# A change to a kernel

A Trainium2 kernel in raw Bass. Each change is traced through the code before it is run; then its result is given, and at the end why.

## The inputs

From the reference program:

~~~python
D_MODEL = 1024
BATCH = 1
SEQ = 512
DEPTH = 1
D_MIX = D_MODEL
D_A = D_MIX // 2
D_B = D_MIX - D_A
N_HEADS_A = 8
HEAD_DIM_A = D_A // N_HEADS_A
N_GROUPS_B = 8
GROUP_DIM_B = D_B // N_GROUPS_B
CHUNK = 128
CONV_WIDTH = 31
D_IN = 2 * D_A + 2 * D_B
D_FF = -(-8 * D_MODEL // (3 * 256)) * 256
N_MOD = 6
EPS = 1e-6
DEPTH_2 = 2
HEAD_DIM = 64
FOX_HEADS = 8
NSA_HEADS = 8
NSA_KV_GROUPS = 2
NSA_GROUP_SIZE = NSA_HEADS // NSA_KV_GROUPS
CMP_BLOCK = 32
CMP_STRIDE = 16
SLC_BLOCK = 64
N_SELECT = 16
WINDOW = 512
Q_BLOCK = 128
POOL_WINDOWS = (2, 4, 8, 16)
POOL_GROUP = D_MODEL // len(POOL_WINDOWS)
FFN_HIDDEN = -(-8 * D_MODEL // (3 * 256)) * 256
RMS_EPS = 1e-6
NEG_INF = -1e30
BIG = 1e30
N_EVEN = (DEPTH_2 + 1) // 2
N_ODD = DEPTH_2 // 2
MIX_WIDTH = (FOX_HEADS + NSA_HEADS) * HEAD_DIM
KV_DIM = NSA_KV_GROUPS * HEAD_DIM
IN_COLS = sum(IN_SIZES)
_drawn_inputs = setup_inputs
def setup_inputs(seed=0):
    out = dict(first_inputs(seed))
    for name, value in second_inputs(seed + 1).items():
        if name != "x":
            out[name + "_2"] = value
    return out
def setup_inputs(seed=0):
    import zlib
    import numpy as np
    out = dict(_drawn_inputs(seed))
    spreads = {}
    factors = {'b_in': 4.644, 'a_ln_g': 4.483, 'a_ln_b': 8.0, 'b_conv_b': 4.27, 'b_gn_b': 6.684}
    for name, (base, spread) in spreads.items():
        noise = np.random.default_rng([zlib.crc32(name.encode()), seed]).standard_normal(out[name].shape)
        drawn = base * np.exp(spread * noise) if base else spread * noise
        out[name] = __import__('jax').numpy.asarray(drawn.astype(out[name].dtype))
    for name, factor in factors.items():
        out[name] = (out[name] * factor).astype(out[name].dtype)
    return out
~~~

## The kernel

This version passes the check below. Parts that the changes do not touch are left out, as marked.

~~~python
from contextlib import ExitStack
import numpy as np
import concourse.bass as bass
from concourse import mybir
F32 = mybir.dt.float32
F32R = mybir.dt.float32r
ALU = mybir.AluOpType
ACT = mybir.ActivationFunctionType
P = 128
S = 512
D = 1024
C = D // P
# ... lines 13 to 19 left out
CF = FF // P
KH = CF // 2
# ... lines 22 to 34 left out
COL = {}
_at = 0
for _n, _w in _SIZES:
    COL[_n] = _at
    _at += _w
NVEC = _at
ADA_N = 8
# ... lines 42 to 46 left out
G = {"w_out": 2, "ffi0": 11, "ffo0": 4, "att5": 2, "att6": 4, "att_out": 2, "ffi1": 11, "ffo1": 4,
     "pool": 1, "ffi2": 11, "ffo2": 4}
ROUND, N0, O0 = {}, {}, {}
LAG = 3
_r, _b, _o = R_P1 + 4, 16, 2 + 16
for _n in ("w_out", "ffi0", "ffo0", "att5", "att6", "att_out", "ffi1", "ffo1", "pool", "ffi2", "ffo2"):
    ROUND[_n], N0[_n], O0[_n] = _r, _b, _o
    _r += G[_n]
    _b += 0 if _n == "pool" else 4 * G[_n]
    _o += 8 if _n == "pool" else (2 if _n.startswith("ffo") else 4) * G[_n]
def build_program(nc, xT, vec, ada_w, w_in, w_out, ffi, ffo, ln_rows, ws, bs, att_w, att_out, bf, pe, w1, w2,
                  pool_w, f2i, f2o, outT):
    ctx = ExitStack()
    with ctx:
        def sb(name, shape, dt=F32):
            return ctx.enter_context(nc.sbuf_tensor(name, shape, dt))
        def sem(name):
            return ctx.enter_context(nc.semaphore(name))
        RAW = [sb(f"raw{i}", [P, KH * P]) for i in range(4)]
        WH = [sb(f"w_hi{i}", [P, KH * P], F32R) for i in range(2)]
        WL = [sb(f"w_lo{i}", [P, KH * P], F32R) for i in range(2)]
        X = sb("x_res", [P, C, S])
# ... lines 69 to 71 left out
        HH = sb("h_hi", [P, C, S], F32R)
        with ExitStack() as sub:
            HS = sub.enter_context(nc.sbuf_tensor("h_scratch", [P, C, S], F32))
        HL = sb("h_lo", [P, C, S], F32R)
        TMP = sb("tmp", [P, 2, S])
        TMP2 = sb("tmp2", [P, 2, S])
        VEC = sb("vec_sb", [P, NVEC])
        MOD = sb("mod", [P, 64])
        GS = sb("gs", [P, 3, C])
        PG = sb("pool_gs", [P, C])
        CACT = sb("c_act", [P, C])
        IDN = sb("ident", [P, P])
# ... lines 84 to 89 stand in the diff
        PS = [ctx.enter_context(nc.psum_tensor(f"bank{i}", [P, S], F32)) for i in range(2)]
        QB = ctx.enter_context(nc.psum_tensor("bank23", [P, 2, S], F32))
        TB = ctx.enter_context(nc.psum_tensor("bank45", [P, 2, S], F32))
# ... lines 93 to 99 stand in the diff
            U = lb("u_act", [P, CA, S])
            V = lb("v_act", [P, CA, S])
            Y = lb("y_pad", [P, CA, S + TAPS])
            SIG = lb("sig", [P, S])
            CV = lb("conv", [P, CA, S])
# ... lines 105 to 115 left out
            AAC = lb("ada_acc", [P, 2, D])
# ... lines 117 to 119 left out
            AWB = lb("ada_w", [P, 4, D])
            R8 = SIG[0:GB, :]
        with ExitStack() as life:
            def lb2(name, shape, dt=F32):
                return life.enter_context(nc.sbuf_tensor(name, shape, dt))
            with ExitStack() as sub:
                W1B = sub.enter_context(nc.sbuf_tensor("w1b", [P, 2, CMPB, P], F32))
            AH = lb2("ao_hi", [P, C, S], F32R)
            AL = lb2("ao_lo", [P, C, S], F32R)
# ... lines 129 to 162 left out
        with ExitStack() as life:
            def lb3(name, shape, dt=F32):
                return life.enter_context(nc.sbuf_tensor(name, shape, dt))
            FH = lb3("hid_hi", [P, CF, S], F32R)
            FL = lb3("hid_lo", [P, CF, S], F32R)
            M = lb3("m_out", [P, C, S])
            RQ = M[:, 0, :]
            SXM, SMM = HS[:, 6, :], HS[:, 7, :]
            TXM, TMM = HS[:, 2:4, :], HS[:, 4:6, :]
            LW, LACC = (M[:, 4 * i:4 * i + 4, :].rearrange("p (r a) s -> p r (a s)", r=2) for i in range(2))
        with ExitStack() as life:
            ZT = life.enter_context(nc.sbuf_tensor("pool_z_tok", [P, TC, D], F32))
        ld = [sem(f"raw_loaded{i}") for i in range(4)]
        whi, wlo, mm = sem("w_hi_ready"), sem("w_lo_ready"), sem("block_multiplied")
        ev = [sem(f"bank{i}_evacuated") for i in range(2)]
        raw_used = sem("raw_block_used")
        ld_ada = [sem(f"ada_block_loaded{i}") for i in range(4)]
        ada_used = sem("ada_block_added")
        ld_late = [sem(f"late_ada_loaded{i}") for i in range(2)]
# ... lines 182 to 187 stand in the diff
            "const_ready", "pool_chain", "c_ready", "mod_ready"))
        store_done = sem("store_done")
        ld_small = sem("att_vectors_loaded")
        wait_held = sem("wait_held")
        x_ready = sem("x_final")
        n_ms = sem("norm_mean_square")
        n_rs = sem("norm_power")
        n_dg = sem("norm_diagonal")
        n_rb = sem("norm_broadcast")
        n_sq = sem("norm_squares")
        n_used = sem("norm_squares_summed")
        n_acc = sem("norm_running_sum")
        n_t = sem("normed_chunk")
        n_hi = sem("normed_chunk_hi")
        n_lo = sem("normed_chunk_lo")
        n_xm = sem("x_times_m")
        n_xms = sem("x_times_m_summed")
        n_mms = sem("m_squares_summed")
        n_st = sem("next_mean_square_steps")
        rq_ready = sem("token_scale_in_sbuf")
        class Norm:
            def __init__(self, count, turn, at, n_acc_):
                self.count, self.turn = count, turn
                self.sq, self.used, self.acc, self.t, self.hi, self.lo = at
                self.acc_end = at[2] + n_acc_
        kinds = (("n1", C, 1, C - 1, C, C, C), ("nb", CA, 1, CA - 1, CA, CA, CA), ("na", CA, 1, CA - 1, CA, CA, CA),
                 ("n2", C, 1, C + 1, C, C, C), ("nf", C, 1, C + 1, C, 0, 0), ("q0", C, 1, C - 1, C, C, C),
# ... lines 215 to 217 left out
        nj, at = {}, [0] * 6
# ... lines 219 to 221 left out
        def split_hi(n, par, s, kc, rnd, first=False):
# ... lines 223 to 225 left out
            nc.scalar.activation(WH[par][:, 0:kc * P], RAW[s][:, 0:kc * P], ACT.Copy).then_inc(whi, 1)
# ... lines 227 to 237 left out
        def follow(name):
            return {"w_out": (C, ROUND["ffi0"]), "ffi0": (KH, ROUND["ffo0"]), "ffo0": (C, ROUND["att5"]),
                    "att5": (C, ROUND["att6"]), "att6": (C, ROUND["att_out"]), "att_out": (C, ROUND["ffi1"]),
                    "ffi1": (KH, ROUND["ffo1"]), "ffo1": None, "ffi2": (KH, ROUND["ffo2"]), "ffo2": None}[name]
        def kc_of(name):
            return KH if name.startswith("ffo") else C
        def phase_splits(name, eng, step, evac):
            kc, nxt = kc_of(name), follow(name)
            uniform = nxt is not None and nxt[0] == kc
            def body(g, last):
                for t in range(4):
                    n = N0[name] + 4 * g + t
# ... lines 250 to 253 left out
                    elif nxt is not None:
                        step(n + 2, t % 2, t - 2, nxt[0], nxt[1])
                    evac(g, t)
            groups(eng, G[name], uniform, body)
# ... lines 258 to 261 left out
        def block(n, par, kc, hi, lo, k0, bank, start, stop, ready=None, between=None):
            pe_ = nc.tensor
            pe_.wait_ge(wlo, n + 1)
            for k in range(kc):
                if ready is not None:
                    pe_.wait_ge(n_lo, ready + k + 1)
                w_h, w_l = WH[par][:, k * P:(k + 1) * P], WL[par][:, k * P:(k + 1) * P]
                pe_.matmul(bank[:, :], w_h, hi[:, k0 + k, :], start=start and k == 0, stop=False)
                pe_.matmul(bank[:, :], w_h, lo[:, k0 + k, :], start=False, stop=False)
                last = pe_.matmul(bank[:, :], w_l, hi[:, k0 + k, :], start=False, stop=stop and k == kc - 1)
# ... lines 272 to 283 stand in the diff
                w_h, w_l = WH[t][:, k * P:(k + 1) * P], WL[t][:, k * P:(k + 1) * P]
                pe_.matmul(PS[t][:, :], w_h, HH[:, k, :], start=k == 0, stop=False)
                pe_.matmul(PS[t][:, :], w_h, HL[:, k, :], start=False, stop=False)
                return pe_.matmul(PS[t][:, :], w_l, HH[:, k, :], start=False, stop=k == C - 1)
            for step in range(C + LAG):
                if step < C:
                    if step == 0:
                        pe_.wait_ge(ev[0], O0[name] // 2)
                        pe_.wait_ge(wlo, n + 1)
                    pe_.wait_ge(n_lo, q.lo + step + 1)
# ... lines 294 to 296 left out
                if step >= LAG:
                    if step == LAG:
                        pe_.wait_ge(ev[1], O0[name] // 2)
# ... lines 300 to 304 left out
            def later(g, t):
                nc.tensor.wait_ge(ev[t % 2], O0[name] // 2 + 2 * g + t // 2)
                block(N0[name] + 4 * g + t, t % 2, C, HH, HL, 0, PS[t % 2], True, True)
            for t in (2, 3):
                later(0, t)
# ... lines 310 to 323 stand in the diff
                m = nc.tensor.matmul(NS[:, i:i + 1], ACC[:, i * P:(i + 1) * P], ONE[:, 0:1], start=True, stop=True)
            m.then_inc(n_used, 1)
        def pe_bcast(nj_, bank=None):
            nc.tensor.wait_ge(n_dg, nj_.turn)
            nc.tensor.matmul((RB if bank is None else bank)[:, :], ONE[:, :], DG, start=True, stop=True).then_inc(n_rb, 1)
        def pe_sum_cross(nj_, js):
            nc.tensor.wait_ge(n_xms, 9 * js + 9)
            nc.tensor.wait_ge(n_mms, 9 * js + 9)
            for a, acc in enumerate((SXM, SMM)):
                for i in range(TC):
                    m = nc.tensor.matmul(NS[:, 4 + 4 * a + i:5 + 4 * a + i], acc[:, i * P:(i + 1) * P], ONE[:, 0:1],
                                         start=True, stop=True)
            m.then_inc(n_used, 1)
        def pe_bcast_next(nj_):
            nc.tensor.wait_ge(n_dg, nj_.turn)
            nc.tensor.matmul(RB2[:, :], ONE[:, :], DG, start=True, stop=True).then_inc(n_rb, 1)
# ... lines 340 to 346 left out
        def diag(nj_, col):
            nc.vector.wait_ge(n_rs, nj_.count)
# ... lines 349 to 364 left out
        def pool_rsqrt(nj_):
            nc.gpsimd.wait_ge(n_ms, nj_.count)
            nc.gpsimd.tensor_tensor(STAT[:, 4:8], STAT[:, 0:4], NHALF[:, 0:4], ALU.pow).then_inc(n_rs, 1)
        def pool_rsqrt_next(nj_):
            nc.gpsimd.wait_ge(n_ms, nj_.count)
# ... lines 370 to 378 left out
        def pool_sum(nj_, K, sq):
            nc.gpsimd.wait_ge(n_sq, nj_.sq + 1)
            for k in range(1, K):
                nc.gpsimd.wait_ge(n_sq, nj_.sq + k + 1)
                if k > 1:
                    nc.gpsimd.wait_ge(n_acc, nj_.acc + k - 1)
                nc.gpsimd.tensor_tensor(ACC, sq(k), sq(0) if k == 1 else ACC, ALU.add).then_inc(n_acc, 1)
        def act_parts(nj_, K, k0=0, shift=None, behind=None):
            for k in range(K):
                nc.scalar.wait_ge(n_t, nj_.t + k + 1)
                if shift is None:
                    nc.scalar.activation(HH[:, k0 + k, :], TMP[:, k % 2, :], ACT.Copy).then_inc(n_hi, 1)
# ... lines 391 to 395 left out
        def dve_parts(nj_, K, src, gain, k0=0, shift=None, bank=None, between=None, before_low=None):
            nc.vector.wait_ge(n_rb, nj_.turn)
            def low(k):
                nc.vector.wait_ge(n_hi, nj_.hi + k + 1)
                hi = HH[:, k0 + k, :].bitcast(F32)
                if shift is None:
                    nc.vector.tensor_tensor(HL[:, k0 + k, :], TMP[:, k % 2, :], hi, ALU.subtract).then_inc(n_lo, 1)
# ... lines 403 to 405 left out
            for k in range(K):
                if k >= 2:
                    nc.vector.wait_ge(n_lo, nj_.lo + k - 1)
                nc.vector.scalar_tensor_tensor(TMP[:, k % 2, :], src(k), gain(k),
                                               (RB if bank is None else bank)[:, :], ALU.mult, ALU.mult).then_inc(n_t, 1)
# ... lines 411 to 421 left out
        def dve_gated(nj_, name, m, b, gate0):
# ... lines 423 to 428 left out
            nc.vector.wait_ge(n_acc, nj_.acc + m[0] + 1)
            nc.vector.tensor_tensor(ACC, ACC, TMP[:, b, :], ALU.add).then_inc(n_acc, 1)
        def act_gated(nj_, name, m, b, half):
            nc.scalar.wait_ge(ev[b], O0[name] // 2 + half + 1)
            nc.scalar.activation(TMP[:, b:b + 1, :], X[:, bass.ds(m, 1), :], ACT.Square).then_inc(n_sq, 1)
        def act_m(nj_, name, m, b, done, gain, js):
# ... lines 435 to 437 left out
            nc.scalar.wait_ge(n_acc, nj_.acc + m)
            if js is None:
                nc.scalar.activation(TMP[:, b, :], PS[b][:, :], ACT.Square).then_inc(ev[b], 1)
            else:
                nc.scalar.wait_ge(n_mms, 9 * js + m + 1)
                nc.scalar.activation(TMP[:, b, :], PS[b][:, :], ACT.Square)
                nc.scalar.activation(TMM[:, b, :], PS[b][:, :], ACT.Square, scale=gain).then_inc(ev[b], 1)
# ... lines 445 to 455 left out
        def dve_m(nj_, name, m, b, half, js):
            nc.vector.wait_ge(ev[b], O0[name] // 2 + half + 1)
            nc.vector.wait_ge(n_acc, nj_.acc + m + 1)
# ... lines 459 to 473 left out
        def dve_renew(r, q, js, xs, gain, use, spread=True, under_power=None, under_broadcast=None):
# ... lines 475 to 495 left out
        def dve_low(q, xs, gain):
            def use(k):
                nc.vector.wait_ge(n_hi, q.hi + k + 1)
# ... lines 499 to 501 left out
        def act_renewed(q, js, xs, gain):
            for k in range(C):
                nc.scalar.wait_ge(xs, k + 1)
                nc.scalar.activation(HH[:, k, :], X[:, k, :], ACT.Copy, scale=gain(k)).then_inc(n_hi, 1)
            nc.scalar.wait_ge(n_rb, q.turn)
            nc.scalar.activation(RQ, RB2[:, :], ACT.Copy).then_inc(rq_ready, 1)
        ff = [{k: sem(f"ffn{j}_{k}") for k in ("silu", "hid", "hid_hi", "hid_lo")} for j in range(3)]
        xs = [sem(f"x_renewed{j}") for j in range(5)]
        def act_ffi(name, s, g, t):
            j, o = 2 * g + t // 2, O0[name] // 2 + 2 * g + t // 2
            if t % 2 == 0:
                nc.scalar.wait_ge(mm, N0[name] + 4 * g + t + 1)
                nc.scalar.activation(TMP[:, t // 2, :], PS[0][:, :], ACT.Silu).then_inc(ev[0], 1)
            else:
                nc.scalar.wait_ge(ev[1], o + 1)
                nc.scalar.activation(FH[:, bass.ds(j, 1), :], TMP2[:, t // 2:t // 2 + 1, :],
                                     ACT.Copy).then_inc(s["hid_hi"], 1)
        def act_ffi_scaled(name, s, g, t):
            j = 2 * g + t // 2
            if t % 2 == 0:
                nc.scalar.wait_ge(ev[0], O0[name] // 2 + j + 1)
                nc.scalar.activation(TMP[:, t // 2, :], TMP[:, t // 2, :], ACT.Silu).then_inc(s["silu"], 1)
            else:
                nc.scalar.wait_ge(s["hid"], j + 1)
                nc.scalar.activation(FH[:, bass.ds(j, 1), :], TMP2[:, t // 2:t // 2 + 1, :],
                                     ACT.Copy).then_inc(s["hid_hi"], 1)
        def dve_ffi_scaled(name, s, g, t, rq):
            j = 2 * g + t // 2
            nc.vector.wait_ge(mm, N0[name] + 4 * g + t + 1)
# ... lines 531 to 533 left out
            else:
                nc.vector.wait_ge(s["silu"], j + 1)
                nc.vector.wait_ge(wlo, N0[name] + 4 * g + t + 2)
                nc.vector.tensor_tensor(TMP2[:, t // 2, :], TMP[:, t // 2, :], PS[1][:, :],
                                        ALU.mult).then_inc(ev[1], 1)
                nc.vector.wait_ge(ev[1], O0[name] // 2 + j + 1)
                nc.vector.tensor_tensor(TMP2[:, t // 2, :], TMP2[:, t // 2, :], RQ, ALU.mult).then_inc(s["hid"], 1)
                nc.vector.wait_ge(s["hid_hi"], j + 1)
                nc.vector.tensor_tensor(FL[:, bass.ds(j, 1), :], TMP2[:, t // 2:t // 2 + 1, :],
                                        FH[:, bass.ds(j, 1), :].bitcast(F32), ALU.subtract).then_inc(s["hid_lo"], 1)
        def dve_ffi(name, s, g, t):
            j, o = 2 * g + t // 2, O0[name] // 2 + 2 * g + t // 2
            if t % 2 == 1:
                nc.vector.wait_ge(mm, N0[name] + 4 * g + t + 1)
                nc.vector.wait_ge(ev[0], o + 1)
                nc.vector.wait_ge(wlo, N0[name] + 4 * g + t + 2)
# ... lines 550 to 552 left out
                nc.vector.tensor_tensor(FL[:, bass.ds(j, 1), :], TMP2[:, t // 2:t // 2 + 1, :],
                                        FH[:, bass.ds(j, 1), :].bitcast(F32), ALU.subtract).then_inc(s["hid_lo"], 1)
        j1 = {k: sem("p1_" + k) for k in (
            "y", "yp0", "yp1", "wc", "cv", "tap", "vt", "vtc", "bn", "bna", "msv", "rsv", "ln1", "ln", "conv", "gm", "xc", "sq", "var", "v32", "sd", "rc",
            "r8t", "r8", "gb", "gx", "yb", "sp", "ya1", "ya")}
        a5 = {k: sem("a5_" + k) for k in (
            "xf", "abs", "ex", "lnx", "lf", "cs", "cr", "ctc", "ngt", "ngc", "hc", "g0", "g1t", "g1", "kc2", "kcf",
            "vcf", "vct", "vctc", "vt", "vtc")}
        a6 = {k: sem("a6_" + k) for k in (
            "sel", "stg", "fvt", "fvc", "qk", "sc", "cs", "ex", "cm", "rc", "nm", "tr", "pt", "pv", "oh", "ol")}
        p10 = {k: sem("pool_" + k) for k in ("window", "z", "zt", "out")}
# ... lines 564 to 572 left out
        def _(sp):
            sp.dma_start(VEC[:, :], vec).then_inc(ld_vec, 16)
            def load(s, src, width):
                sp.dma_start(RAW[s][:, 0:width], src).then_inc(ld[s], 16)
# ... lines 577 to 600 left out
            def ada_loads(end):
                while loaded[0] < end:
                    i = loaded[0]
                    sp.wait_ge(ada_used, i - 3)
# ... lines 605 to 623 left out
            for t in range(4):
                sp.wait_ge(wlo, N0["w_out"] + t + 1)
                load(t, w_out[4 + t], C * P)
                ada_loads(min(sum(ADA_STEPS[:17 + t]) + 4, ADA_B))
            def stream(name, src, width, base=0, first=0):
                with sp.Fori(first, G[name]) as g:
                    for s in range(4):
                        sp.wait_ge(wlo, N0[name] + 4 * g + s - 3)
                        load(s, src[bass.ds(base + 4 * g + s, 1), :, :].rearrange("a p n -> (a p) n"), width)
            stream("ffi0", ffi, C * P)
            stream("ffo0", ffo, KH * P)
# ... lines 635 to 638 left out
            stream("ffo1", f2o, KH * P)
            for s in range(4):
                sp.wait_ge(wlo, N0["ffi2"] - 3 + s)
# ... lines 642 to 646 left out
            stream("ffo2", f2o, KH * P, base=16)
# ... lines 648 to 652 left out
        def _(pool):
            cnt = [0]
            def chain(ins):
                cnt[0] += 1
                ins.then_inc(pool_chain, 1)
                pool.wait_ge(pool_chain, cnt[0])
            chain(pool.memset(IDN[:, :], 0.0))
# ... lines 660 to 665 stand in the diff
            chain(pool.memset(GSEL[:, :], 0.0))
            for h in range(2):
                chain(pool.memset(GSEL[64 * h:64 * h + 64, h:h + 1], 1.0 / 64))
            chain(pool.memset(SELG[:, :, :], 0.0))
            sg = SELG[:, :, :].rearrange("g c (h d) -> g c h d", h=2)
            chain(pool.affine_select(out=sg, in_=sg, compare_op=ALU.not_equal, fill=1.0, base=0,
                                     pattern=[[-2, CA], [-1, 2], [0, 64]], channel_multiplier=1))
            chain(pool.memset(Y[:, :, 0:TAPS - 1], 0.0))
            chain(pool.memset(Y[:, :, S + TAPS - 1:S + TAPS], 0.0))
            chain(pool.tensor_tensor(D32[:, :], IDN[:, 0:32], IDN[:, 32:64], ALU.add))
            for t in (2, 3):
                chain(pool.tensor_tensor(D32[:, :], D32[:, :], IDN[:, 32 * t:32 * t + 32], ALU.add))
            pool.memset(ONE[:, :], 1.0).then_inc(const_ready, 1)
# ... lines 679 to 682 left out
            def conv_tiles(c):
                w = VEC[:, COL["conv_w"] + 32 * c:COL["conv_w"] + 32 * c + 32]
# ... lines 685 to 694 left out
            pool.affine_select(out=WS[:, :, :], in_=WS[:, :, :], compare_op=ALU.is_ge, fill=0.0, base=0,
                               pattern=[[0, HA], [1, P]], channel_multiplier=-1).then_inc(const_ready, 1)
            pool.wait_ge(j1["msv"], 1)
            pool.tensor_tensor(STAT[:, 12:16], STAT[:, 8:12], NHALF[:, :], ALU.pow).then_inc(j1["rsv"], 1)
            for q, sq in (("nb", lambda k: Y[:, k, 0:S]), ("na", sq_p1)):
# ... lines 700 to 706 stand in the diff
            for i in range(2):
                late_load(i, ada_w[ADA_A + ADA_B + i])
            for i in range(ADA_C):
                w, acc = LW[:, i % 2, :], LACC[:, i // C, :]
                pool.wait_ge(ld_late[i % 2], 16 * (i // 2 + 1))
                pool.tensor_scalar(w, w, CACT[:, i % C:i % C + 1], None, ALU.mult).then_inc(late_mul, 1)
                pool.wait_ge(late_mul, i + 1)
                if i:
                    pool.wait_ge(late_used, i)
                pool.tensor_tensor(acc, w, acc, ALU.add).then_inc(late_used, 1)
                if i + 2 < ADA_C:
                    pool.wait_ge(late_used, i + 1)
# ... lines 719 to 725 left out
            chain(pool.memset(W1B[:, :, :, :], 0.0))
            chain(pool.memset(W2B[:, :, :], 0.0))
# ... lines 728 to 731 left out
            chain(pool.iota(DM[:, :], pattern=[[1, S]], base=-(S - P), channel_multiplier=-1,
                            allow_small_or_imprecise_dtypes=True))
            chain(pool.affine_select(out=DM[:, :], in_=DM[:, :], compare_op=ALU.is_ge, fill=NEG, base=S - P,
                                     pattern=[[-1, S]], channel_multiplier=1))
            chain(pool.iota(DC[:, :, :], pattern=[[-P, TC], [16, NCMP]], base=CMPB - 1, channel_multiplier=-1,
                            allow_small_or_imprecise_dtypes=True))
            chain(pool.affine_select(out=DC[:, :, :], in_=DC[:, :, :], compare_op=ALU.is_ge, fill=NEG,
# ... lines 739 to 746 left out
            chain(pool.memset(SI[:, :], 0.0))
            for r in range(4):
                chain(pool.affine_select(out=SI[:, :], in_=SI[:, :], compare_op=ALU.not_equal, fill=-1.0, base=-32 * r,
                                         pattern=[[-1, NH]], channel_multiplier=1))
            for h in range(NH):
                chain(pool.memset(SL[:, h:h + 1], 2.0 ** -(h + 1)))
# ... lines 753 to 755 left out
            pool.wait_ge(ff[1]["hid_lo"], CF)
            for g in range(4):
                w, pair_ = 2 ** (g + 1), PA[:, :, g, :]
                chain(pool.memset(pair_, 1.0 / w))
                for c in range(w - 1):
                    chain(pool.memset(PA[:, 0, g, c:c + 1], 1.0 / (c + 1)))
                chain(pool.affine_select(out=pair_, in_=pair_, compare_op=ALU.is_ge, fill=0.0, base=0,
                                         pattern=[[0, 2], [1, 144]], channel_multiplier=-1))
                chain(pool.affine_select(out=pair_, in_=pair_, compare_op=ALU.is_ge, fill=0.0, base=w - 1,
                                         pattern=[[0, 2], [-1, 144]], channel_multiplier=1))
                for v in range(2):
                    ins = pool.tensor_tensor(PA[:, v, g, 0:P], PA[:, v, g, 0:P], IDN[:, :], ALU.subtract)
# ... lines 768 to 774 left out
        @blk.tensor
        def _(pe_):
            def ada_sums(j, bank, sem_, count):
                pe_.wait_ge(sem_, count)
                for k in range(C):
# ... lines 780 to 785 stand in the diff
            ada_sums(0, PS[5], raw_used, C)
            pe_bcast(nj["n1"])
            ada_sums(1, PS[5], raw_used, 2 * C)
            def first_two(n, bank_count, order, ready, at=None):
                def part(t, k, e):
                    w_h, w_l = WH[t][:, k * P:(k + 1) * P], WL[t][:, k * P:(k + 1) * P]
                    pe_.matmul(PS[t][:, :], w_h, HH[:, k, :], start=e == 0, stop=False)
                    pe_.matmul(PS[t][:, :], w_h, HL[:, k, :], start=False, stop=False)
                    return pe_.matmul(PS[t][:, :], w_l, HH[:, k, :], start=False, stop=e == C - 1)
                for step in range(C + LAG):
# ... lines 796 to 800 left out
                    if at is not None:
                        at(step)
                    if step < C:
# ... lines 804 to 806 left out
                        pe_.wait_ge(n_lo, ready + step + 1)
# ... lines 808 to 887 left out
            first_two(0, 1, range(C), nj["n1"].lo)
            for n in range(2, 16):
                pe_.wait_ge(ev[n % 2], n // 2 + 1)
                block(n, n % 2, C, HH, HL, 0, PS[n % 2], True, True, None, lambda k: inside(n, k))
                if n in (5, 7, 9):
                    conv((n - 3) // 2)
                for e in {6: (0,), 8: (1, 2), 10: (3,)}.get(n, ()):
                    group_mean(e)
# ... lines 896 to 903 stand in the diff
            def other_half(step):
                if step == 3:
                    pe_sum(nj["na"])
                if step == 4:
                    pe_bcast(nj["na"])
            first_two(N0["w_out"], O0["w_out"] // 2, (4, 5, 6, 7, 0, 1, 2, 3), nj["nb"].lo, other_half)
# ... lines 910 to 924 stand in the diff
            pe_bcast(nj["q0"])
            def lin(name, g, t, ready=None, between=None):
                pe_.wait_ge(ev[t % 2], O0[name] // 2 + 2 * g + t // 2)
                block(N0[name] + 4 * g + t, t % 2, C, HH, HL, 0, PS[t % 2], True, True, ready, between)
            lin("att5", 0, 0, nj["q0"].lo)
            lin("att5", 0, 1)
            lin("att5", 0, 2)
            pe_.wait_ge(ev[1], O0["att5"] // 2 + 1)
# ... lines 933 to 938 left out
            def v_turn(dst, bank, wait_for, cnt, done, src):
                pe_.wait_ge(wait_for, cnt)
                for i in range(TC):
                    m = pe_.transpose(bank[:, i * P:(i + 1) * P], src[:, i * P:(i + 1) * P], IDN[:, :])
                m.then_inc(done, 1)
            v_turn(VST, PS[4], ev[1], O0["att5"] // 2 + 3, a5["vt"], VF)
            pe_.wait_ge(ld_att, 16 * 4)
            for kv in range(2):
                pe_.wait_ge(ev[kv], O0["att5"] // 2 + 2)
# ... lines 948 to 954 left out
            def lin_step(name, j, k, first=None, last=None):
                t, n = j % 2, N0[name] + j
                hi, lo = (AH, AL) if name == "att_out" else (HH, HL)
                if first is None:
                    first, last = k == 0, k == C - 1
                if first:
                    pe_.wait_ge(ev[t], O0[name] // 2 + j // 2)
# ... lines 962 to 982 left out
            def fv_turn(it):
                pe_.wait_ge(ev[0], O0["att6"] // 2 + 2 * it + 2)
# ... lines 985 to 991 left out
            def qk(it, x):
# ... lines 993 to 997 left out
                if kind == "fox" and x == 0:
                    pe_.wait_ge(ev[1], O0["att6"] // 2 + 2 * it + 1)
                if kind == "cmp":
                    pe_.wait_ge(ev[1], O0["att6"] // 2 + 2 * it + 2)
# ... lines 1002 to 1039 left out
            def pv(it, x):
# ... lines 1041 to 1047 left out
                bank = PS[6] if kind == "fox" else PS[7]
# ... lines 1049 to 1116 left out
            def pool_windows(g):
                pe_.wait_ge(p10["window"], g + 1)
                pe_.wait_ge(p10["zt"], TC * (g + 1))
                for mo in range(2):
                    pe_.wait_ge(ev[mo], O0["pool"] // 2 + g)
# ... lines 1122 to 1140 left out
        def _(act):
            act.wait_ge(ld_vec, 16)
            act.activation(CACT[:, :], VEC[:, COL["c"]:COL["c"] + C], ACT.Silu).then_inc(c_ready, 1)
# ... lines 1144 to 1160 left out
            def before_block(n):
# ... lines 1162 to 1172 left out
                if n == 12:
                    act.wait_ge(j1["v32"], 1)
                    act.activation(R32[:, 1, :], R32[:, 0, :], ACT.Sqrt).then_inc(j1["sd"], 1)
                    for i in range(TC):
                        act.wait_ge(j1["vt"], i + 1)
                        act.activation(VT[:, i, :], (PS[2], PS[3], PS[4], PS[7])[i][:, :], ACT.Copy).then_inc(j1["vtc"], 1)
                    act.wait_ge(j1["r8t"], 1)
                    act.activation(R8[:, :], NS[0:GB, :], ACT.Copy).then_inc(j1["r8"], 1)
                if n == 14:
                    for c in range(CA):
                        group_silu(c)
# ... lines 1184 to 1189 stand in the diff
                    split_hi(n + 2, n % 2, (n + 2) % 4, C, R_P1 + (n + 2) // 4)
                elif n == 14:
                    split_hi(n + 2, n % 2, n - 14, C, ROUND["w_out"])
                act.wait_ge(mm, n + 1)
                b, c = n % 2, n // 2
# ... lines 1195 to 1199 left out
                            act.wait_ge(j1["y"], c)
                        act.activation(SIG[:, :], PS[1][:, :], ACT.Sigmoid, bias=vcol("b_in", n)).then_inc(ev[1], 1)
                elif n < 12:
                    if n == 8:
                        act.wait_ge(j1["y"], CA)
# ... lines 1205 to 1210 stand in the diff
                    act.activation(sq_p1(3), YA[:, 3, :], ACT.Square).then_inc(n_sq, 1)
                    split_hi(17, 1, 1, C, ROUND["w_out"])
            act_parts(nj["nb"], CA, k0=CA, behind=last_square)
            act_parts(nj["na"], CA)
# ... lines 1215 to 1221 stand in the diff
            act_parts(nj["q0"], C)
            def evac5(g, t):
                act.wait_ge(mm, N0["att5"] + 4 * g + t + 1)
                bank, b = PS[t % 2], t % 2
                if (g, t) == (0, 0):
                    act.wait_ge(ld_small, 16 * 3)
                    act.activation(LX, bank[0:NH, :], ACT.Identity, bias=BF[:, 0:1]).then_inc(ev[b], 1)
# ... lines 1229 to 1232 left out
                elif (g, t) == (0, 1):
                    act.activation(NG, bank[0:3 * NH, :], ACT.Sigmoid).then_inc(ev[b], 1)
                elif (g, t) == (1, 0):
                    act.activation(KS[:, :], bank[:, :], ACT.Copy).then_inc(ev[b], 1)
                elif (g, t) == (1, 1):
                    act.activation(VF[:, :], bank[:, :], ACT.Copy).then_inc(ev[b], 1)
                    act.wait_ge(a5["vt"], 1)
                    act.activation(VST[:, :, :], PS[4][:, :].rearrange("p (a b) -> p a b", a=TC), ACT.Copy).then_inc(a5["vtc"], 1)
                elif (g, t) == (1, 2):
                    act.activation(KW[:, :], bank[:, :], ACT.Copy).then_inc(ev[b], 1)
                elif (g, t) == (1, 3):
                    act.activation(VF[:, :], bank[:, :], ACT.Copy).then_inc(ev[b], 1)
# ... lines 1245 to 1247 left out
            for g in range(2):
                for t in range(4):
                    split_hi(N0["att5"] + 4 * g + t + 2, t % 2, (t + 2) % 4, C, ROUND["att5"] + g + (t >= 2))
                    evac5(g, t)
            def cmp_tail(sl):
                if sl == 3:
                    for kv in range(2):
                        act.wait_ge(a5["g1t"], kv + 1)
                        act.activation(G1[:, kv, :], PS[2 + kv][:, 128:128 + NCMP], ACT.Copy).then_inc(a5["g1"], 1)
                elif sl == 6:
                    for kv in range(2):
                        act.wait_ge(a5["kc2"], kv + 1)
                        act.activation(KCF[:, kv, :], PS[2 + kv][:, 256:256 + NCMP], ACT.Copy).then_inc(a5["kcf"], 1)
                elif sl == 9:
                    act.wait_ge(a5["vct"], 1)
                    act.activation(VCT[:, :], PS[2][0:NCMP, 384:384 + P], ACT.Copy).then_inc(a5["vctc"], 1)
                    act.wait_ge(a5["vt"], 2)
                    act.activation(VWT[:, :, :], PS[5][:, :].rearrange("p (a b) -> p a b", a=TC), ACT.Copy).then_inc(a5["vtc"], 1)
            def att_block(j):
# ... lines 1267 to 1270 left out
                act.activation(dst[:, :], PS[t % 2][:, :], ACT.Copy, scale=(1.0, 0.125)[t in (0, 3)]).then_inc(ev[t % 2], 1)
            def take(it, x):
# ... lines 1273 to 1279 left out
                act.activation(dst[:, :, 0:L], TB[0:rows, :, 0:L], ACT.Copy).then_inc(a6["pt"], 1)
# ... lines 1281 to 1297 left out
            def out_hi(it, b):
                act.wait_ge(a6["pv"], NP_ * it + (NP_ if b else FOX_END))
                act.activation(AH[:, it + 4 * b, :], PS[6 + b][:, :], ACT.Copy).then_inc(a6["oh"], 1)
            for p in range(5):
                it = p - 1
                for sl in range(SLOTS):
                    if p == 0:
                        cmp_tail(sl)
                    else:
                        if sl == 0:
# ... lines 1308 to 1310 left out
                            act.activation(FVT[:, :, :], TB[:, 0, :].rearrange("p (a b) -> p a b", a=TC),
                                           ACT.Copy).then_inc(a6["fvc"], 1)
# ... lines 1313 to 1345 left out
            def pool_scaled(g):
                act.wait_ge(n_rs, nj["q2"].count)
# ... lines 1348 to 1352 left out
            def pool_squares(o):
# ... lines 1354 to 1358 left out
                if o >= 2:
                    act.wait_ge(n_acc, nj["r3"].acc + o)
# ... lines 1361 to 1372 left out
            phase_splits("ffi2", act, act_step, lambda g, t: act_ffi_scaled("ffi2", ff[2], g, t))
            m_phase("ffo2", "r4", 56)
        @blk.vector
        def _(dve):
            dve.wait_ge(c_ready, 1)
            for i in range(ADA_A):
# ... lines 1379 to 1382 left out
                if k == 0:
                    dve.tensor_scalar(AAC[:, j, :], RAW[i % 4][:, 0:D], CACT[:, 0:1], None, ALU.mult).then_inc(raw_used, 1)
                else:
                    dve.scalar_tensor_tensor(AAC[:, j, :], RAW[i % 4][:, 0:D], CACT[:, k:k + 1], AAC[:, j, :], ALU.mult,
                                             ALU.add).then_inc(raw_used, 1)
                if i == ADA_A - 4:
                    dve.wait_ge(const_ready, 1)
                    dve_diag(nj["n1"], D)
            split_lo(0, 0, 0, C)
            dve.wait_ge(ada_sum, 2)
            dve.tensor_tensor(MOD[:, 0:16], PS[5][:, 0:16], VEC[:, COL["ada_b"]:COL["ada_b"] + 16], ALU.add).then_inc(mod_ready, 2)
            dve.wait_ge(mod_ready, 2)
            def gain(slot, scale0, norm):
                return dve.scalar_tensor_tensor(GS[:, slot, :], MOD[:, scale0:scale0 + C], 1.0,
                                                VEC[:, COL[norm]:COL[norm] + C], ALU.add, ALU.mult)
            gain(0, 8, "norm1").then_inc(mod_ready, 1)
            dve.wait_ge(mod_ready, 3)
            dve_parts(nj["n1"], C, lambda k: X[:, k, :], lambda k: GS[:, 0, k:k + 1], shift=lambda k: MOD[:, k:k + 1],
                      between=lambda k: split_lo(1, 1, 1, C) if k == 1 else None)
            def ada_add(i):
                j, k = divmod(i, C)
                dve.wait_ge(ld_ada[i % 4], 16 * (i // 4 + 1))
# ... lines 1405 to 1411 stand in the diff
                                             ALU.mult, ALU.add).then_inc(ada_used, 1)
            def group_bank(c):
                return PS[4] if c in (0, 3) else PS[7]
            def tap(k):
                w = VEC[:, COL["conv_1"] + k:COL["conv_1"] + k + 1]
# ... lines 1417 to 1423 left out
                elif k < TAPS:
                    ins = dve.scalar_tensor_tensor(dst, Y[:, 0, k:k + S], w, dst, ALU.mult, ALU.add)
                else:
                    ins = dve.tensor_tensor(CV[:, 0, :], CV[:, 0, :], ACC, ALU.add)
# ... lines 1428 to 1509 left out
            dve_parts(nj["nb"], CA, lambda k: CV[:, k, :], lambda k: vcol("on_b", k), k0=CA, bank=PS[4], between=beside,
# ... lines 1511 to 1513 left out
            dve_clear_acc(nj["n2"])
            dve.wait_ge(ada_sum, 3)
            dve.tensor_tensor(MOD[:, 16:24], PS[5][:, 16:24], VEC[:, COL["ada_b"] + 16:COL["ada_b"] + 24], ALU.add).then_inc(mod_ready, 1)
            dve.tensor_tensor(PG[:, :], VEC[:, COL["pool_s"]:COL["pool_s"] + C],
                              VEC[:, COL["norm_g2"] + 40:COL["norm_g2"] + 48], ALU.mult).then_inc(mod_ready, 1)
            dve.wait_ge(mod_ready, 5)
            for n in range(C):
# ... lines 1521 to 1526 stand in the diff
            dve.wait_ge(mod_ready, 6)
            gain(1, 32, "norm2").then_inc(mod_ready, 1)
            dve_diag(nj["n2"], D, mean=False)
# ... lines 1530 to 1544 stand in the diff
            dve_diag(nj["nf"], D)
            dve.wait_ge(n_rb, nj["nf"].turn)
            for k in range(C):
                if k >= 2:
                    dve.wait_ge(xs[0], k - 1)
                dve.scalar_tensor_tensor(TMP[:, k % 2, :], X[:, k, :], GS[:, 2, k:k + 1], RB[:, :], ALU.mult,
                                         ALU.mult).then_inc(n_t, 1)
                dve.wait_ge(n_t, nj["nf"].t + k + 1)
                dve.tensor_scalar(X[:, k, :], TMP[:, k % 2, :], MOD[:, 48 + k:49 + k], None, ALU.add).then_inc(xs[0], 1)
            dve_mean(nj["q0"], D)
            dve.wait_ge(n_ms, nj["q0"].count)
            dve.tensor_copy(STAT[:, 8:12], STAT[:, 0:4])
            dve_diag(nj["q0"], D, mean=False)
            dve.wait_ge(xs[0], C)
            dve_parts(nj["q0"], C, lambda k: X[:, k, :], lambda k: vcol("norm_g2", k))
            def evac5(g, t):
                done_n = N0["att5"] + 4 * g + t + 1
                if (g, t) == (0, 0):
                    dve.wait_ge(ev[0], O0["att5"] // 2 + 1)
# ... lines 1564 to 1706 left out
            dve.wait_ge(ff[1]["hid_lo"], CF)
# ... lines 1708 to 1710 left out
            def pool_sums(o):
                b = o % 2
                dve.wait_ge(ev[b], O0["pool"] // 2 + o // 2 + 1)
# ... lines 1714 to 1718 left out
                dve.wait_ge(n_acc, nj["r3"].acc + o + 1)
# ... lines 1720 to 1733 left out
            dve.wait_ge(ff[2]["hid_lo"], CF)
# ... lines 1735 to 1798 left out
~~~

## The check

Each version is built for the chip and then run in the instruction-level simulator with its race detector on. The run must end, and the outputs must be finite and agree with the reference within bounds. A version can fail by a data race, a semaphore race, a deadlock, NaN or inf, wrong values, a read of memory that it has not written, or a refusal by the build. The simulator fills memory that was never written with NaN and refuses most reads of bytes that still belong to an earlier tile. The race detector takes semaphore waits and drains, with what follows from them, as order. Queue order serves between TensorE's matmuls and transposes, except in the row-tile case below; on another engine it does not order a compute instruction's write after an earlier compute instruction's read, whatever the distance. It also counts as data races, when nothing orders them, two engines on one PSUM bank and 32-partition quadrant, reads included; two matmuls from different row tiles of one tiling mode into one bank and quadrant; and two Pool instructions in which different Q7 cores both read or both write the same 16 partitions, the cores being counted from each operand's start partition. A wait on an engine's compute instruction covers its earlier compute instructions. Most reads of SBUF or PSUM bytes last written under another tensor's name are refused, padding included.

## Change 1, to the kernel above

~~~diff
--- before.py
+++ after.py
@@ -84,6 +84,8 @@
         ONE = sb("ones", [P, P])
         STAT = sb("stat", [P, 16])
         NHALF = sb("nhalf", [P, 4])
+        SEL4 = sb("row_group", [P, 4])
+        AE = [RAW[3][:, D:D + 2 * P], RAW[2][:, D:D + 2 * P]] + [HS[:, 0, 2 * P * i:2 * P * i + 2 * P] for i in range(2)]
         ACC = TMP2[:, 0, :]
         DG = TMP2[:, 1, :]
         LX, LA, LE, NG = TMP[0:NH, 0, :], TMP[0:NH, 1, :], TMP2[0:NH, 0, :], TMP2[0:3 * NH, 1, :]
@@ -93,7 +95,7 @@
         PS += [QB[:, 0, :], QB[:, 1, :], TB[:, 0, :], TB[:, 1, :]]
         PS += [ctx.enter_context(nc.psum_tensor(f"bank{i}", [P, S], F32)) for i in (6, 7)]
         NS, RB, RB2 = PS[6], PS[7], PS[5]
-        PAD = sb("pad_to_row", [P, 21])
+        PAD = sb("pad_to_row", [P, 17])
         with ExitStack() as life:
             def lb(name, shape, dt=F32):
                 return life.enter_context(nc.sbuf_tensor(name, shape, dt))
@@ -182,6 +184,7 @@
         late_mul, late_used = sem("late_ada_multiplied"), sem("late_ada_added")
         ada_mul = sem("ada_block_multiplied")
         ada_sum = sem("ada_vector_summed")
+        ada_row, ada_flat = sem("ada_rows_summed"), sem("ada_rows_in_sbuf")
         ld_x, ld_vec, ld_ln, ld_ws, ld_bs, ld_att = (sem(n) for n in (
             "x_loaded", "vec_loaded", "ln_loaded", "ws_loaded", "bs_loaded", "att_const_loaded"))
         const_ready, pool_chain, c_ready, mod_ready = (sem(n) for n in (
@@ -272,12 +275,17 @@
                 if between is not None and k < kc - 1:
                     between(k)
             last.then_inc(mm, 1)
-        def pe_phase(name, hi, lo, ready):
-            with nc.tensor.Fori(0, G[name]) as g:
+        def pe_phase(name, hi, lo, ready, behind_first):
+            def up(g, t, lows=None):
+                nc.tensor.wait_ge(ev[t % 2], O0[name] // 2 + 2 * g + t // 2)
+                block(N0[name] + 4 * g + t, t % 2, C, hi, lo, 0, PS[t % 2], True, True, lows)
+            for t in range(4):
+                up(0, t, ready if t == 0 else None)
+                if t == 0:
+                    behind_first()
+            with nc.tensor.Fori(1, G[name]) as g:
                 for t in range(4):
-                    nc.tensor.wait_ge(ev[t % 2], O0[name] // 2 + 2 * g + t // 2)
-                    block(N0[name] + 4 * g + t, t % 2, C, hi, lo, 0, PS[t % 2], True, True,
-                          ready if t == 0 else None)
+                    up(g, t)
         def pe_phase_renewed(name, q):
             pe_, n = nc.tensor, N0[name]
             def part(t, k):
@@ -310,14 +318,21 @@
             with nc.tensor.Fori(1, G[name]) as g:
                 for t in range(4):
                     later(g, t)
-        def pe_down(name, hid_ready):
-            with nc.tensor.Fori(0, G[name]) as g:
+        def pe_down(name, hid_ready, behind_first=None):
+            def down(g, t):
+                if t % 2 == 0:
+                    nc.tensor.wait_ge(ev[t // 2], O0[name] // 2 + g)
+                nc.tensor.wait_ge(hid_ready, KH * (t % 2 + 1))
+                block(N0[name] + 4 * g + t, t % 2, KH, FH, FL, KH * (t % 2), PS[t // 2],
+                      t % 2 == 0, t % 2 == 1)
+            if behind_first is not None:
                 for t in range(4):
-                    if t % 2 == 0:
-                        nc.tensor.wait_ge(ev[t // 2], O0[name] // 2 + g)
-                    nc.tensor.wait_ge(hid_ready, KH * (t % 2 + 1))
-                    block(N0[name] + 4 * g + t, t % 2, KH, FH, FL, KH * (t % 2), PS[t // 2],
-                          t % 2 == 0, t % 2 == 1)
+                    down(0, t)
+                    if t == 0:
+                        behind_first()
+            with nc.tensor.Fori(0 if behind_first is None else 1, G[name]) as g:
+                for t in range(4):
+                    down(g, t)
         def pe_sum(nj_):
             nc.tensor.wait_ge(n_acc, nj_.acc_end)
             for i in range(TC):
@@ -660,6 +675,9 @@
             chain(pool.affine_select(out=IDN[:, :], in_=IDN[:, :], compare_op=ALU.not_equal, fill=1.0, base=0,
                                      pattern=[[-1, P]], channel_multiplier=1))
             chain(pool.memset(NHALF[:, :], -0.5))
+            chain(pool.memset(SEL4[:, :], 0.0))
+            for g in range(4):
+                chain(pool.memset(SEL4[32 * g:32 * g + 32, g:g + 1], 1.0 / 32))
             chain(pool.memset(GD[:, :], 0.0))
             for h in range(2):
                 chain(pool.memset(GD[64 * h:64 * h + 64, 64 * h:64 * h + 64], 1.0 / 64))
@@ -700,7 +718,7 @@
                 pool_sum(nj[q], CA, sq)
                 pool_rsqrt(nj[q])
             pool_rsqrt(nj["n2"])
-            pool.wait_ge(ada_sum, 6)
+            pool.wait_ge(ada_row, 4)
             chain(pool.memset(LACC, 0.0))
             def late_load(i, src):
                 pool.dma_start(LW[:, i % 2, :], src).then_inc(ld_late[i % 2], 16)
@@ -780,6 +798,20 @@
                     acc = (AAC[:, j % 2, :] if j < ADA_N - 2 else LACC[:, j - ADA_N + 2, :])[:, k * P:(k + 1) * P]
                     m = pe_.matmul(bank[:, C * j + k:C * j + k + 1], acc, ONE[:, 0:1],
                                    start=True, stop=True)
+                m.then_inc(ada_sum, 1)
+            def ada_rows(j, sem_, count):
+                pe_.wait_ge(sem_, count)
+                acc = AAC[:, j % 2, :] if j < ADA_N - 2 else LACC[:, j - ADA_N + 2, :]
+                bank = PS[4] if j == ADA_N - 1 else PS[5]
+                for g in range(4):
+                    m = pe_.matmul(bank[32 * g:32 * g + 32, P:3 * P].rearrange("p (c m) -> p c m", c=2), ONE[:, 0:32],
+                                   acc.rearrange("p (c g m) -> p g c m", c=2, g=4)[:, g], start=True, stop=True)
+                m.then_inc(ada_row, 1)
+            def ada_turn(j):
+                pe_.wait_ge(ada_flat, j - 1)
+                for c in range(2):
+                    m = pe_.matmul(PS[5][:, C * j + 4 * c:C * j + 4 * c + 4], AE[max(j - 4, 0)][:, c * P:(c + 1) * P],
+                                   SEL4[:, :], start=True, stop=True)
                 m.then_inc(ada_sum, 1)
             pe_.wait_ge(const_ready, 1)
             pe_sum(nj["n1"])
@@ -896,8 +928,9 @@
                 for e in {7: (0,), 9: (1, 2), 11: (3,)}.get(n, ()):
                     group_var(e)
                 if n in (7, 13):
-                    j = 2 + n // 13
-                    ada_sums(j, PS[5], ada_used, C * (j - 1))
+                    ada_rows(2 + n // 13, ada_used, C * (1 + n // 13))
+                if n in (9, 15):
+                    ada_turn(2 + n // 15)
                 if n in (12, 13):
                     group_scale(2 * (n - 12))
                     group_scale(2 * (n - 12) + 1)
@@ -910,15 +943,20 @@
             for n in range(2, C):
                 pe_.wait_ge(ev[n % 2], O0["w_out"] // 2 + n // 2)
                 block(N0["w_out"] + n, n % 2, C, HH, HL, 0, PS[n % 2], True, True)
+                if n == 4:
+                    ada_rows(4, ada_used, C * 3)
                 if n == 6:
-                    ada_sums(4, PS[5], ada_used, C * 3)
+                    ada_turn(4)
             pe_sum(nj["n2"])
             pe_bcast(nj["n2"])
-            ada_sums(5, PS[5], ada_used, C * 4)
-            pe_phase("ffi0", HH, HL, nj["n2"].lo)
-            for j in range(2):
-                ada_sums(ADA_N - 2 + j, PS[5], late_used, C * (j + 1))
-            pe_down("ffo0", ff[0]["hid_lo"])
+            ada_rows(5, ada_used, C * 4)
+            pe_phase("ffi0", HH, HL, nj["n2"].lo, lambda: ada_turn(5))
+            ada_rows(6, late_used, C)
+            ada_rows(7, late_used, 2 * C)
+            def last_turns():
+                ada_turn(6)
+                ada_turn(7)
+            pe_down("ffo0", ff[0]["hid_lo"], last_turns)
             pe_sum(nj["nf"])
             pe_bcast(nj["nf"])
             pe_sum(nj["q0"])
@@ -1184,6 +1222,9 @@
                     act_squares(nj["nb"], CA, lambda k: CV[:, k, :], lambda k: act.wait_ge(j1["yb"], k + 1), lambda k: Y[:, k, 0:S])
                 if n == 15:
                     act_squares(nj["na"], 3, lambda k: YA[:, k, :], lambda k: act.wait_ge(j1["ya"], k + 1), sq_p1)
+            def ada_flatten(j):
+                act.wait_ge(ada_row, j - 1)
+                act.activation(AE[max(j - 4, 0)], (PS[4] if j == ADA_N - 1 else PS[5])[:, P:3 * P], ACT.Copy).then_inc(ada_flat, 1)
             for n in range(16):
                 before_block(n)
                 if n < 14:
@@ -1205,6 +1246,8 @@
                     act.activation(V[:, n - 8, :], PS[b][:, :], ACT.Gelu, bias=vcol("b_in", n)).then_inc(ev[b], 1)
                 else:
                     act.activation(U[:, n - 12, :], PS[b][:, :], ACT.Gelu, bias=vcol("b_in", n)).then_inc(ev[b], 1)
+                if n in (8, 14):
+                    ada_flatten(2 + n // 14)
             def last_square(k):
                 if k == 1:
                     act.wait_ge(j1["ya"], CA)
@@ -1215,7 +1258,10 @@
             phase_splits("w_out", act, act_step,
                          lambda g, t: act_gated(nj["n2"], "w_out", 4 * g + t, t % 2, 2 * g + t // 2))
             act_parts(nj["n2"], C, shift=lambda k: MOD[:, 24 + k:25 + k])
+            ada_flatten(5)
             phase_splits("ffi0", act, act_step, lambda g, t: act_ffi("ffi0", ff[0], g, t))
+            ada_flatten(6)
+            ada_flatten(7)
             phase_splits("ffo0", act, act_step,
                          lambda g, t: act_gated(nj["nf"], "ffo0", 2 * g + t // 2, t // 2, g) if t % 2 else None)
             act_squares(nj["q0"], C, lambda k: X[:, k, :], lambda k: act.wait_ge(xs[0], k + 1), sq_m)
@@ -1405,7 +1451,10 @@
                 if i:
                     dve.wait_ge(ada_used, i)
                 if k == 0:
-                    dve.wait_ge(ada_sum, j + 1)
+                    if j < 2:
+                        dve.wait_ge(ada_sum, j + 1)
+                    else:
+                        dve.wait_ge(ada_row, j - 1)
                     dve.tensor_scalar(AAC[:, j % 2, :], AWB[:, i % 4, :], CACT[:, 0:1], None, ALU.mult).then_inc(ada_used, 1)
                 else:
                     dve.scalar_tensor_tensor(AAC[:, j % 2, :], AWB[:, i % 4, :], CACT[:, k:k + 1], AAC[:, j % 2, :],
@@ -1521,6 +1570,9 @@
                 split_lo(N0["w_out"] + n + 2, n % 2, (n + 2) % 4, C)
                 dve_gated(nj["n2"], "w_out", (n, N0["w_out"] + n + 1), n % 2, 16)
                 ada_step(16 + n)
+                if n == 5:
+                    dve.wait_ge(ada_row, 3)
+                    dve.tensor_copy(AE[0], PS[5][:, P:3 * P]).then_inc(ada_flat, 1)
             dve.wait_ge(ada_sum, 5)
             dve.tensor_tensor(MOD[:, 24:40], PS[5][:, 24:40], VEC[:, COL["ada_b"] + 24:COL["ada_b"] + 40], ALU.add).then_inc(mod_ready, 1)
             dve_mean(nj["n2"], D)
@@ -1530,15 +1582,13 @@
             dve.wait_ge(mod_ready, 7)
             dve_parts(nj["n2"], C, lambda k: X[:, k, :], lambda k: GS[:, 1, k:k + 1],
                       shift=lambda k: MOD[:, 24 + k:25 + k])
-            dve.wait_ge(ada_sum, 6)
-            dve.tensor_tensor(MOD[:, 40:48], PS[5][:, 40:48], VEC[:, COL["ada_b"] + 40:COL["ada_b"] + 48], ALU.add).then_inc(mod_ready, 1)
             phase_splits("ffi0", dve, dve_step, lambda g, t: dve_ffi("ffi0", ff[0], g, t))
             dve.wait_ge(ff[0]["hid_lo"], CF)
             dve.wait_ge(ada_sum, ADA_N)
-            dve.tensor_tensor(MOD[:, 48:64], PS[5][:, 48:64], VEC[:, COL["ada_b"] + 48:COL["ada_b"] + 64], ALU.add).then_inc(mod_ready, 1)
+            dve.tensor_tensor(MOD[:, 40:64], PS[5][:, 40:64], VEC[:, COL["ada_b"] + 40:COL["ada_b"] + 64], ALU.add).then_inc(mod_ready, 1)
+            dve.wait_ge(mod_ready, 8)
+            gain(2, 56, "normf").then_inc(mod_ready, 1)
             dve.wait_ge(mod_ready, 9)
-            gain(2, 56, "normf").then_inc(mod_ready, 1)
-            dve.wait_ge(mod_ready, 10)
             dve_clear_acc(nj["nf"])
             phase_splits("ffo0", dve, dve_step, lambda g, t: dve_gated(
                 nj["nf"], "ffo0", (2 * g + t // 2, N0["ffo0"] + 4 * g + t + 1), t // 2, 40) if t % 2 else None)
~~~

### Trace

**Step 1, the hunks in order.**
- SEL4 [P,4]; AE = RAW[3] and RAW[2] columns 1024:1280, plus HS[:,0,0:256] and HS[:,0,256:512].
- PAD 21→17.
- Semaphores `ada_row`, `ada_flat`.
- `pe_phase`: group 0 peeled, callback after block 0.
- `pe_down`: optional peel.
- Pool: SEL4 memsets.
- Pool's LACC gate is now `ada_row` 4.
- PE: `ada_rows`, `ada_turn` on PS[5], and PS[4] for j=7.
- PE calls in phase 1, w_out, ffi0, ffo0.
- ACT: `ada_flatten` at n=8 and 14, then for 5, 6, 7.
- DVE: AAC reuse waits; a copy at w_out n=5; MOD 40:64 merged, `mod_ready` renumbered.

**Step 2, space and constants.** SEL4 adds 4 columns and PAD drops 4. FF is 2816, so CF=22, KH=11 and RAW is 1408 wide; 1280 fits. SEL4 is zeroed, then set to 1/32 at partitions 0, 32, 64, 96, each chained. `ONE` follows and raises `const_ready`, which PE awaits before anything.

**Step 3, arithmetic.** `acc.rearrange("p (c g m) -> p g c m", c=2, g=4)[:, g]` takes columns 512c+128g+m, shape [128,2,128]. With `ONE[:, 0:32]` the output is 32 equal rows at 32g, 256 fp32 columns, inside one bank. The turn yields out[m,g] = 32·v/32 at column 8j+4c+g, and chunk 4c+g is the old k. Values agree. All 128 partitions of 128:384 are written before a flatten reads them. The operands are fp32 in SBUF and the output starts are 0/32/64/96, legal column tiles per the Trainium skill's TensorE page. All four use K=128, so no differing row tiles meet in a bank.

**Step 4, does `start=True` destroy columns 0:64 of PS[5]?** The PSUM page of the Trainium skill says it clears bits, not data. Each ada output is a single start/stop matmul, so nothing needs those bits.

**Step 5, counts.** Rows 2..7 bring `ada_row` to 1..6; flattens 2..7 bring `ada_flat` to 1..6; `ada_sum` is 2 after the old sums, then 3..8. `ada_flatten(j)` waits j-1, `ada_turn(j)` waits j-1. The indices: n=7→2, 13→3; ACT 8→2, 14→3; PE 9→2, 15→3. Two engines raise `ada_flat`: ACT, ACT, DVE, ACT. Can ACT's fourth come before DVE's third? Flatten 5 needs `ada_row` 4, issued after `ada_turn(4)`, which waits `ada_flat` 3. Flatten 4 needs `ada_row` 3, after turn 3, which waited 2. No semaphore race.

**Step 6, AE[0] reuse.** Flatten 3 waits for rows 3, behind turn 2; the DVE copy waits for rows 4, behind turn 3. So every overwrite follows the read. SP's loads in these phases have width C*P=1024, disjoint. The wide ffo0 loads wait on `wlo` from late in ffi0, after DVE awaited `ada_sum` 5 and ffi0's `mm`; ffi0 block 1 follows turn 5, so AE[1] is also free.

**Step 7, AE[2], AE[3] against HL.** HS is released before HL is allocated, so HS chunk 0 is HL chunk 0, which ffi0 streams in every block. ACT's flatten 6 waits `ada_row` 5, raised after all 44 ffi0 blocks. HL is next written for q0, after DVE awaited `ada_sum` 8, thus after both turns. The turns read under the name h_scratch, as written.

**Step 8, phase 1 in PS[5].** Flatten 2 needs rows 2, before block 8; turn 2 follows block 9, whose split ACT issued at n=7. No cycle. DVE reads PS[5][:,16:24] after only `ada_sum` 3, while flatten 3 (ACT) and turn 3 (PE) now come later than before. Is either unordered? `dve_parts(nb)` waits `n_hi` from `act_parts(nb)`, after the ACT loop with flatten 3. For turn 3: the HL chunks 0..3 that `first_two(w_out)` needs can only be made by DVE's na parts in lines 1511 to 1513, since the w_out loop's first step awaits a finished block. Those parts wait `n_rb` at na's turn, and `pe_bcast(nj["na"])` is in `other_half`, after turn 3. The call is left out, but its place is forced. PE's next write, rows 4, follows block 4, whose `wlo` DVE raises after the MOD read. Whether hidden `inside`/`conv` code uses PS[5] columns 128:384 is left out.

**Step 9, rows 4 moved from n=6 to n=4.** PE stops after w_out block 4 for `ada_used` 24. DVE iteration 5's second split would need block 5, so the adds must reach 24 by step index 20. `ADA_STEPS` is left out. The last SP call for these blocks is `ada_loads(min(sum(ADA_STEPS[:20]) + 4, ADA_B))`, and streaming starts right behind it. All 32 blocks must be loaded by it, since PE needs `ada_used` 32, so the sum over the first 20 steps is at least 28. That exceeds 24, by n=3. No deadlock. DVE's copy at n=5 waits for rows 4, already issued; turn 4 follows block 6, whose split is from n=4.

**Step 10, AAC reuse.** Local j=2 rewrites AAC[0] after `ada_row` 1 (rows 2), local j=3 rewrites AAC[1] after 2 (rows 3). Correct. Pool clears LACC after `ada_row` 4, the last AAC read, at the same PE position as the old `ada_sum` 6.

**Step 11, rows 5 and ffi0.** DVE's read of 24:40 precedes its `dve_diag(n2)`, which `pe_bcast(n2)` awaits, and rows 5 come after. ACT reaches flatten 5 after `act_parts(n2)`, which block 0 needs as well; turn 5 then waits 4. The loop covers g=1..10 with unchanged `ev` targets, and the `n_lo` wait is only needed once. Other callers of `pe_phase` would lack an argument; none is printed, and the later ffi phases have the renewed form.

**Step 12, ffo0.** DVE waits for `ada_sum` 8 before its ffo0 phase, yet turns 6 and 7 now stand behind ffo0 block 0. Does that block need DVE's ffo0 phase? It needs `wlo` N0+1, and ffi0's last group splits ffo0 blocks 0 and 1 through `step(n + 2, t % 2, t - 2, ...)`. `hid_lo` 11 and `ev[0]` come from ffi0. Block 0 runs, then the turns. ACT's flattens 6 and 7 wait only for rows 6 and 7, gated by Pool's `late_used`, which needs neither. Flatten 7 reads PS[4] while turn 6 may write PS[5]: different banks. Rows 6 overwrite 128:384 after turn 5 saw flatten 5 done.

**Step 13, `mod_ready`.** After gain 1 it is 7; the merged add makes 8, gain 2 makes 9, with matching waits. Gates 40:48 are first used in ffo0, after these. A hidden wait for 10 would hang; none is printed.

**Step 14, weighing.** No fault was met. The riskiest access is DVE's read of PS[5][:,16:24] beside turn 3, closed by the na broadcast wait; next is rows 4 at n=4, closed by the SP load bound. What remains is in unseen lines: other use of PS[5]'s upper columns, or a stale `mod_ready` target. The forecast is that the version passes.

Verdict before the run: it passes the check (chance of passing: 85 in 100).

### Result

The version passed the check. It also gave the right result on a Trainium2 chip.

## Why change 1 passed

A near version failed with a data race:

~~~text
RaceCondition: Single-core race (core 0)
READ(raw2) without proper synchronization with prior op WRITE(raw2) that updates raw_loaded2 to 352, but this READ only waited on raw_loaded2 >= 336. The prior op is SDMA packets on HWDGE queue of SP (qSPDynamicHW) engines 0,1,2,3,4,5,6,7,8,9,10,11,12,13,14,15 (#148 on engine 0).
Prior Instruction I-330 :  SP DMACopy out=[dt.float32@raw2_set:[[1408, 128], [1, 1408]], R64[SP_bcreg0_lo:SP_bcreg0_hi]] in=[dt.float32@in_ffo_set:R[SP_tmp_328][[1408, 128], [1, 1408]], R64[SP_bcreg0_lo:SP_bcreg0_hi]] queue=qSPDynamicHW mode=Copy oob_is_err=True cce_op=AluOpType.bypass single_packet=False ant_dge_precooked=True  update:S[raw_loaded2]+=16
[cut]
~~~

From that version to this one:

~~~diff
--- before.py
+++ after.py
@@ -276,10 +276,15 @@
                     between(k)
             last.then_inc(mm, 1)
-        def pe_phase(name, hi, lo, ready):
-            with nc.tensor.Fori(0, G[name]) as g:
+        def pe_phase(name, hi, lo, ready, behind_first):
+            def up(g, t, lows=None):
+                nc.tensor.wait_ge(ev[t % 2], O0[name] // 2 + 2 * g + t // 2)
+                block(N0[name] + 4 * g + t, t % 2, C, hi, lo, 0, PS[t % 2], True, True, lows)
+            for t in range(4):
+                up(0, t, ready if t == 0 else None)
+                if t == 0:
+                    behind_first()
+            with nc.tensor.Fori(1, G[name]) as g:
                 for t in range(4):
-                    nc.tensor.wait_ge(ev[t % 2], O0[name] // 2 + 2 * g + t // 2)
-                    block(N0[name] + 4 * g + t, t % 2, C, hi, lo, 0, PS[t % 2], True, True,
-                          ready if t == 0 else None)
+                    up(g, t)
         def pe_phase_renewed(name, q):
             pe_, n = nc.tensor, N0[name]
@@ -946,10 +951,10 @@
             pe_bcast(nj["n2"])
             ada_rows(5, ada_used, C * 4)
-            pe_phase("ffi0", HH, HL, nj["n2"].lo)
+            pe_phase("ffi0", HH, HL, nj["n2"].lo, lambda: ada_turn(5))
             ada_rows(6, late_used, C)
             ada_rows(7, late_used, 2 * C)
             def last_turns():
-                for j in (5, 6, 7):
-                    ada_turn(j)
+                ada_turn(6)
+                ada_turn(7)
             pe_down("ffo0", ff[0]["hid_lo"], last_turns)
             pe_sum(nj["nf"])
~~~

The place most easily broken is `AE[1]`, which is `RAW[2][:, D:D + 2 * P]`, columns 1024 to 1279. `ada_flatten(5)` writes it and `ada_turn(5)` reads it. The narrow loads stop at column 1023, but `stream("ffo0", ffo, KH * P)` loads 1408 columns and covers it.

The near version held turn 5 in `last_turns`, behind ffo0's first block. SP's first wide load into slot 2 waits only for `wlo >= N0["ffo0"] + 2 - 3`, which is 67. That is reached near the end of ffi0, so nothing made the load wait for turn 5 or turn 5 for the load. The message shows this: a READ(raw2) with `raw_loaded2 >= 336` behind it, against the `in_ffo` write to 352. Slot 2 has 4 + 4 + 2 + 11 = 21 loads before ffo0, so 352 is the first wide one. The cut message does not print the reader; turn 5 is likely.

Here `behind_first()` issues turn 5 after ffi0's first block (24). Low part 66, which brings `wlo` to 67, reuses the `WL` buffer of block 64, so it must follow that block's `mm`, and a wait on a TensorE instruction covers its earlier ones. The deciding rule comes from the check's text and the code's waits.

The trace in hindsight. The forecast was right. Step 6 decided it: "ffi0 block 1 follows turn 5, so AE[1] is also free" is the chain that the near version lacked. Two slips. Step 2 says that SEL4 is set to 1/32 "at partitions 0, 32, 64, 96"; the memsets fill `SEL4[32 * g:32 * g + 32, g:g + 1]`, all 32 partitions of each group, and the sum 32·v/32 in step 3 needs that. Step 9 says "DVE iteration 5's second split would need block 5"; the w_out loop prints one `split_lo` per iteration, and that one needs block 5. Its bound, 28 adds against 24 needed, still holds, on the reading that SP and DVE share `ADA_STEPS`. Step 8 inferred the na parts from left-out lines, and steps 8 and 13 left open hidden use of PS[5] and a hidden wait on `mod_ready` 10. The pass shows neither breaks the simulated run.

To carry over. When a value is parked in the unused tail of a streamed buffer, find the first load wide enough to reach that tail, and check that the semaphore count which releases it can only be reached after the last read of the parked value.
